# A change to a kernel

A Trainium2 kernel in Tile. Each change is traced through the code before it is run; then its result is given, and at the end why.

## The inputs

From the reference program:

~~~python
D_MODEL = 1024
BATCH = 1
SEQ = 2048
DEPTH = 1
N_GROUPS = 4
GROUP_WIDTH = D_MODEL // N_GROUPS
HEADS_PER_GROUP = 4
HEAD_DIM = GROUP_WIDTH // HEADS_PER_GROUP
DIFF_QK_DIM = HEAD_DIM // 2
D_FF = 4 * D_MODEL
CHUNK = 64
Q_BLOCK = 128
CONV_WIDTH = 4
NORM_EPS = 1e-6
IN_WIDTHS = (GROUP_WIDTH,) * 4 + (GROUP_WIDTH,) * 3 + (GROUP_WIDTH,) * 4 + (HEADS_PER_GROUP,) + (GROUP_WIDTH,) * 4 + (HEADS_PER_GROUP,) * 2
IN_COLS = 15 * GROUP_WIDTH + 3 * HEADS_PER_GROUP
kernel_name = "hybrid_parallel_groups_hgrn2_diff_fox_mlstm"
_drawn_inputs = setup_inputs
def setup_inputs(seed: int = 0) -> dict:
    key = jax.random.key(seed)
    ks = jax.random.split(key, 24)
    D, G, H, L = D_MODEL, GROUP_WIDTH, HEADS_PER_GROUP, DEPTH
    nrm = jax.random.normal
    f32 = jnp.float32
    return {
        "x": nrm(ks[0], (BATCH, SEQ, D), f32),
        "c": nrm(ks[1], (BATCH, D), f32),
        "w_ada": nrm(ks[2], (L, D, 6 * D), f32) * 0.5 * D ** -0.5,
        "b_ada": 0.01 * nrm(ks[3], (L, 6 * D), f32),
        "norm_mix_gain": 1.0 + 0.05 * nrm(ks[4], (L, D), f32),
        "norm_ff_gain": 1.0 + 0.05 * nrm(ks[5], (L, D), f32),
        "w_in": nrm(ks[6], (L, D, IN_COLS), f32) * D ** -0.5,
        "w_out": nrm(ks[7], (L, D, D), f32) * D ** -0.5,
        "hg_lb_logits": 0.5 * nrm(ks[8], (L, G), f32),
        "hg_norm_gain": 1.0 + 0.05 * nrm(ks[9], (L, HEAD_DIM), f32),
        "diff_qn_gain": 1.0 + 0.05 * nrm(ks[10], (L, DIFF_QK_DIM), f32),
        "diff_kn_gain": 1.0 + 0.05 * nrm(ks[11], (L, DIFF_QK_DIM), f32),
        "diff_lambda": 0.1 * nrm(ks[12], (L, 4, DIFF_QK_DIM), f32),
        "diff_sub_gain": 1.0 + 0.05 * nrm(ks[13], (L, HEAD_DIM), f32),
        "fox_qn_gain": 1.0 + 0.05 * nrm(ks[14], (L, HEAD_DIM), f32),
        "fox_kn_gain": 1.0 + 0.05 * nrm(ks[15], (L, HEAD_DIM), f32),
        "fox_f_bias": jnp.linspace(1.0, 4.0, H, dtype=f32)[None, :] + 0.01 * nrm(ks[16], (L, H), f32),
        "mlstm_conv": nrm(ks[17], (L, CONV_WIDTH, 2 * G), f32) * CONV_WIDTH ** -0.5,
        "mlstm_i_bias": 0.01 * nrm(ks[18], (L, H), f32),
        "mlstm_f_bias": jnp.linspace(3.0, 6.0, H, dtype=f32)[None, :] + 0.01 * nrm(ks[19], (L, H), f32),
        "w_ff1": nrm(ks[20], (L, D, D_FF), f32) * D ** -0.5,
        "w_ff2": nrm(ks[21], (L, D_FF, D), f32) * D_FF ** -0.5,
    }
def setup_inputs(seed=0):
    import zlib
    import numpy as np
    out = dict(_drawn_inputs(seed))
    spreads = {}
    factors = {'b_ada': 3.581,
     'norm_mix_gain': 4.061,
     'hg_norm_gain': 8.0,
     'diff_qn_gain': 8.0,
     'diff_kn_gain': 8.0,
     'diff_lambda': 5.894,
     'diff_sub_gain': 36.481,
     'fox_qn_gain': 21.798,
     'fox_kn_gain': 23.573,
     'mlstm_i_bias': 200.0,
     'norm_ff_gain': 8.0,
     'mlstm_conv': 3.647}
    for name, (base, spread) in spreads.items():
        noise = np.random.default_rng([zlib.crc32(name.encode()), seed]).standard_normal(out[name].shape)
        drawn = base * np.exp(spread * noise) if base else spread * noise
        out[name] = __import__('jax').numpy.asarray(drawn.astype(out[name].dtype))
    for name, factor in factors.items():
        out[name] = (out[name] * factor).astype(out[name].dtype)
    return out
~~~

## The kernel

This version passes the check below. Parts that the changes do not touch are left out, as marked.

~~~python
from collections import deque
from contextlib import ExitStack
import concourse.bass as bass
import concourse.tile as tile
from concourse import mybir
from concourse._compat import with_exitstack
from concourse.masks import make_identity
F32 = mybir.dt.float32
F32R = mybir.dt.float32r
BF16 = mybir.dt.bfloat16
U8 = mybir.dt.uint8
AF = mybir.ActivationFunctionType
ALU = mybir.AluOpType
AX = mybir.AxisListType
PSUM = bass.MemoryType.PSUM
DRAM = bass.MemoryType.DRAM
P = 128
S = 2048
D = 1024
KT = D // P
H = 4
G = 256
HD = 64
DQ = 32
DFF = 4096
CT = 512
NC = S // CT
TB = CT // P
EPS = 1e-6
BIG = 1e30
XMIN = -41.5
LAM_INIT = 0.2
SLOPES = [2.0 ** (-8.0 * (h + 1) / H) for h in range(H)]
O_HQ, O_HF, O_HI, O_HG = 0, 256, 512, 768
O_DQ, O_DK, O_DV = 1024, 1280, 1536
O_FQ, O_FK, O_FV, O_FG, O_FF = 1792, 2048, 2304, 2560, 2816
O_MQ, O_MK, O_MV, O_MO, O_MI = 2820, 3076, 3332, 3588, 3844
WCOLS = 268
class Slots:
    def __init__(self, tiles, name=""):
        self.tiles = list(tiles)
        self.free_ = deque(range(len(self.tiles)))
        self.name = name
        self.low = len(self.tiles)
    def get(self):
        if not self.free_:
            raise RuntimeError(f"no slot left in {self.name}")
        i = self.free_.popleft()
        self.low = min(self.low, len(self.free_))
        return i
    def put(self, *idx):
        self.free_.extend(idx)
    def __getitem__(self, i):
        return self.tiles[i]
@with_exitstack
def hybrid_block(ctx: ExitStack, tc: tile.TileContext, a: dict, out: bass.AP, dbg: dict):
    nc = tc.nc
    cnt = [0]
    def nm(s):
        cnt[0] += 1
        return f"{s}_{cnt[0]}"
    def f32(ap):
        return ap.bitcast(F32)
    nc.scalar.preload_act_table_set("natural_log_exp_and_others")
    cp = ctx.enter_context(tc.tile_pool(name="const", bufs=1))
    sm = ctx.enter_context(tc.tile_pool(name="small", bufs=2))
    wp = ctx.enter_context(tc.tile_pool(name="weights", bufs=1))
    dr = ctx.enter_context(tc.tile_pool(name="scratch", bufs=1, space=DRAM))
    pp = ctx.enter_context(tc.tile_pool(name="psum", bufs=1, space=PSUM))
    ap = ctx.enter_context(tc.tile_pool(name="arena", bufs=1))
    NFA, NFB, NLS, NST, KST = dbg.get("mem", (18, 18, 12, 4, 2))
    AR = ap.tile([P, (28 + NLS) * 512], F32R, name="AR")
    LW = NFA * 512 + NFB * 520
    AF_ = ap.tile([P, max(LW + NST * KST * WCOLS, 17408)], F32, name="AF")
    hTh = AR[:, 0:4096].rearrange("p (k t) -> p k t", k=KT)
    hTl = AR[:, 4096:8192].rearrange("p (k t) -> p k t", k=KT)
    def cutup(arena, w0, n, w):
        return Slots([arena[:, w0 + i * w:w0 + (i + 1) * w] for i in range(n)])
    LQ = 8192 + NLS * 512
    LS = cutup(AR, 8192, NLS, CT)
    QS = cutup(AR, LQ, 4, CT)
    TS = cutup(AR, LQ + 2048, 4, CT)
    KS = cutup(AR, LQ + 4096, 4, CT)
    FA = cutup(AF_, 0, NFA, CT)
    FB = cutup(AF_, NFA * 512, NFB, 520)
    raws = cutup(AF_, LW, NST, KST * WCOLS)
    tw = [LW - 4 * 520]
    def setup_tile(p, n):
        w = tw[0]
        tw[0] += n
        assert tw[0] <= LW
        return AF_[:p, w:w + n]
    banks = [pp.tile([P, 512], F32, name=f"bank{i}") for i in range(8)]
    rings = dbg.get("st", (2, 2, 1, 3, 0))
    psl = {}
    for tag, n, b in zip("STODR", rings, (sum(rings[:i]) for i in range(5))):
        psl[tag] = Slots(banks[b:b + n]) if n else psl["D"]
    psl["O"] = Slots([b[:, i * 256:(i + 1) * 256] for b in psl["O"].tiles for i in range(2)])
    def ps(tag):
        s = psl[tag]
        i = s.get()
        s.put(i)
        return s[i]
    def small(shape, tag, bufs=2, dtype=F32):
        return sm.tile(shape, dtype, tag=tag, name=nm(tag), bufs=bufs)
    ident = cp.tile([P, P], F32, name="ident")
    make_identity(nc, ident)
    identb = cp.tile([P, P], BF16, name="identb")
    nc.gpsimd.tensor_copy(identb, ident)
    ones = cp.tile([P, P], F32, name="ones")
    nc.vector.memset(ones, 1.0)
    rows1 = setup_tile(64, P)
    rows2 = setup_tile(32, P)
    cols = cp.tile([P, 96], F32, name="cols")
    R_C, R_G1, R_B, R_G2, R_FQ, R_FK, R_DQ, R_DK, R_SUB, R_HG, R_LB, R_CV = 0, 8, 16, 64, 72, 73, 74, 75, 76, 77, 78, 80
    def col(r):
        return cols[:, r:r + 1]
    nc.sync.dma_start(rows1[R_C:R_C + 8], a["c"].rearrange("o (r p) -> (o r) p", p=P))
    nc.sync.dma_start(rows1[R_G1:R_G1 + 8], a["norm_mix_gain"].rearrange("o (r p) -> (o r) p", p=P))
    nc.sync.dma_start(rows1[R_B:R_B + 48], a["b_ada"].rearrange("o (r p) -> (o r) p", p=P))
    pst = ps("R")
    nc.tensor.transpose(pst[:, :64], rows1, ident[:64, :64])
    nc.vector.tensor_copy(cols[:, 0:64], pst[:, :64])
    cact = cp.tile([P, KT], F32, name="cact")
    ce = setup_tile(P, KT)
    nc.scalar.activation(ce, cols[:, R_C:R_C + 8], AF.Exp, scale=-1.0)
    nc.vector.tensor_scalar_add(ce, ce, 1.0)
    nc.vector.reciprocal(ce, ce)
    nc.vector.tensor_mul(cact, cols[:, R_C:R_C + 8], ce)
    whi = Slots([wp.tile([P, KT, WCOLS], F32R, name=f"whi{i}") for i in range(2)])
    wlo = Slots([wp.tile([P, KT, WCOLS], F32R, name=f"wlo{i}") for i in range(2)])
    def ring(s):
        i = s.get()
        s.put(i)
        return s[i]
    def soon(key):
        return tc.high_priority(dbg.get("soon", {"b": 100}).get(key, 0))
    def split_w(r, h, l, e=None):
        if (e or dbg.get("hi", "act")) == "act":
            nc.scalar.activation(h, r, AF.Copy)
        else:
            nc.vector.tensor_copy(h, r)
        nc.gpsimd.tensor_tensor(l, r, f32(h), ALU.subtract)
    def load_w(pieces, n, stage=raws):
        h, l = ring(whi), ring(wlo)
        step = stage[0].shape[1] // n
        for k0 in range(0, KT, step):
            ks = slice(k0, k0 + step)
            r = ring(stage)[:, :step * n].rearrange("p (k n) -> p k n", k=step)
            for c0, src in pieces:
                w = src.shape[-1]
                nc.sync.dma_start(r[:, :, c0:c0 + w], src[k0 * P:(k0 + step) * P].rearrange("(k p) n -> p k n", p=P))
            split_w(r, h[:, ks, :n], l[:, ks, :n])
        return h, l
    w_in = a["w_in"][0]
    w_ada = a["w_ada"][0]
    mod = cp.tile([P, 48], F32, name="mod")
    cact32 = setup_tile(P, KT * 32).rearrange("p (k n) -> p k n", n=32)
    nc.vector.tensor_copy(cact32, cact.unsqueeze(2).broadcast_to([P, KT, 32]))
    sel = cp.tile([P, 1], F32, name="sel")
    nc.vector.tensor_reduce(sel, ident.rearrange("p (q n) -> p q n", n=32)[:, :, 0], AX.X, ALU.add)
    def ada_first(g):
        po = ps("S")
        for k in range(KT):
            t = ring(FA)
            (nc.sync, nc.scalar)[k % 2].dma_start(t, w_ada[k * P:(k + 1) * P, g * 512:(g + 1) * 512])
            q = k % 4
            nc.tensor.matmul(po[q * 32:(q + 1) * 32, :], cact32[:, k, :], t, start=(k < 4), stop=(k >= 4))
        r = ring(FA)
        nc.vector.tensor_copy(r, po)
        pm = ps("T")
        for j in range(4):
            nc.tensor.matmul(pm[:, j:j + 1], r[:, j * P:(j + 1) * P], sel, start=True, stop=True)
        nc.vector.tensor_add(mod[:, 4 * g:4 * g + 4], pm[:, 0:4], cols[:, R_B + 4 * g:R_B + 4 * g + 4])
    def ada(b, acc, raw):
        for u in range(4):
            r = raw[u % 2].rearrange("p (k n) -> p k n", k=2)
            nc.sync.dma_start(r, w_ada[u * 256:(u + 1) * 256, b * G:(b + 1) * G].rearrange("(k p) n -> p k n", p=P))
            for k in range(2):
                ck = cact[:, u * 2 + k:u * 2 + k + 1]
                if u == 0 and k == 0:
                    nc.vector.tensor_scalar_mul(acc, r[:, k], ck)
                else:
                    nc.vector.scalar_tensor_tensor(acc, r[:, k], ck, acc, ALU.mult, ALU.add)
        pm = ps("R")
        for j in range(2):
            nc.tensor.matmul(pm[:, j:j + 1], acc[:, j * P:(j + 1) * P], ones[:, 0:1], start=True, stop=True)
        nc.vector.tensor_add(mod[:, 2 * b:2 * b + 2], pm[:, 0:2], cols[:, R_B + 2 * b:R_B + 2 * b + 2])
    def mod_gain(dst, g, s, k0=0, k1=KT):
        nc.vector.tensor_scalar_add(dst[:, k0:k1], mod[:, s + k0:s + k1], 1.0)
        nc.vector.tensor_mul(dst[:, k0:k1], dst[:, k0:k1], cols[:, g + k0:g + k1])
    def newton(o, ss, inv_n, n):
        ms = small([P, 32], "nw_ms")[:, :n]
        nc.vector.tensor_scalar(ms, ss, inv_n, EPS, ALU.mult, ALU.add)
        y = small([P, 32], "nw_y")[:, :n]
        nc.scalar.activation(y, ms, AF.Ln)
        nc.scalar.activation(y, y, AF.Exp, scale=-0.5)
        t = small([P, 32], "nw_t")[:, :n]
        nc.vector.tensor_mul(t, y, y)
        nc.vector.scalar_tensor_tensor(t, t, -0.5, ms, ALU.mult, ALU.mult)
        nc.vector.scalar_tensor_tensor(o, t, 1.5, y, ALU.add, ALU.mult)
    def prep_load(c):
        xs = []
        for tb in range(TB):
            pair = [FB.get(), FB.get()]
            xs.append(pair)
            t0 = c * CT + tb * P
            for u in range(2):
                nc.sync.dma_start(FB[pair[u]][:, :512], a["x"][0, t0:t0 + P, u * 512:(u + 1) * 512])
        return xs
    def prep_norm(xs):
        ss = small([P, TB], "pss")
        for tb, pair in enumerate(xs):
            s2 = small([P, 2], "pss2", 4)
            for u in range(2):
                nc.scalar.activation(ring(KS), FB[pair[u]][:, :512], AF.Square, accum_out=s2[:, u:u + 1])
            nc.vector.tensor_add(ss[:, tb:tb + 1], s2[:, 0:1], s2[:, 1:2])
        r = small([P, TB], "prs")
        newton(r, ss, 1.0 / D, TB)
        for tb, pair in enumerate(xs):
            for u in range(2):
                x = FB[pair[u]][:, :512]
                nc.vector.tensor_scalar_mul(x, x, r[:, tb:tb + 1])
    ada_first(0)
    ada_first(2)
    x0 = prep_load(0)
    A1 = cp.tile([P, KT], F32, name="A1")
    A2 = cp.tile([P, KT], F32, name="A2")
    W0 = load_w([(0, w_in[:, O_FK:O_FK + G])], G)
    mod_gain(A1, R_G1, 8, 0, 4)
    ada_first(1)
    ada_first(3)
    mod_gain(A1, R_G1, 8, 4, 8)
    prep_norm(x0)
    def halves_d(n, rows):
        return [[dr.tile([rows, CT], F32, name=f"{n}{c}_{u}") for u in range(2)] for c in range(NC)]
    qA_d, kA_d = halves_d("qA", 2 * P), halves_d("kA", 2 * P)
    qB_d, kB_d = halves_d("qB", 2 * 66), halves_d("kB", 2 * 66)
    qD_d, kD_d = halves_d("qD", 4 * 97), halves_d("kD", 4 * 97)
    h2h_d = [[dr.tile([P, CT], F32, name=f"h2h{c}_{k}") for k in range(KT)] for c in range(NC)]
    h2l_d = [[dr.tile([P, CT], F32, name=f"h2l{c}_{k}") for k in range(KT)] for c in range(NC)]
    hh_d = [dr.tile([P, KT, CT], F32, name=f"hh{c}") for c in range(NC)]
    hl_d = [dr.tile([P, KT, CT], F32, name=f"hl{c}") for c in range(NC)]
    sg_d = [[dr.tile([P, CT], F32, name=f"sg{c}_{j}") for j in range(2)] for c in range(NC)]
    x1_d = [dr.tile([P, D], F32, name=f"x1_{t}") for t in range(S // P)]
    vF_d = [dr.tile([CT, H, P], F32, name=f"vF{c}") for c in range(NC)]
    vD_d = [dr.tile([CT, H, P], F32, name=f"vD{c}") for c in range(NC)]
    yh_d = [[dr.tile([P, CT], F32, name=f"yh{c}_{k}") for k in range(KT)] for c in range(NC)]
    yl_d = [[dr.tile([P, CT], F32, name=f"yl{c}_{k}") for k in range(KT)] for c in range(NC)]
    nc.sync.dma_start(rows2[0:8], a["norm_ff_gain"].rearrange("o (r p) -> (o r) p", p=P))
    for r, n, w in ((R_FQ, "fox_qn_gain", 64), (R_FK, "fox_kn_gain", 64), (R_DQ, "diff_qn_gain", 32),
                    (R_DK, "diff_kn_gain", 32), (R_SUB, "diff_sub_gain", 64), (R_HG, "hg_norm_gain", 64)):
        nc.sync.dma_start(rows2[r - 64:r - 63, :].rearrange("o (i w) -> o i w", w=w),
                          a[n].unsqueeze(1).broadcast_to([1, P // w, w]))
    nc.sync.dma_start(rows2[R_LB - 64:R_LB - 62], a["hg_lb_logits"].rearrange("o (r p) -> (o r) p", p=P))
    nc.sync.dma_start(rows2[R_CV - 64:R_CV - 48], a["mlstm_conv"].rearrange("o j (r p) -> (o j r) p", p=P))
    brow = setup_tile(1, 12)
    nc.sync.dma_start(brow[:, 0:4], a["fox_f_bias"])
    nc.sync.dma_start(brow[:, 4:8], a["mlstm_i_bias"])
    nc.sync.dma_start(brow[:, 8:12], a["mlstm_f_bias"])
    lrow = setup_tile(1, 4 * DQ).rearrange("o (u d) -> o u d", d=DQ)
    nc.sync.dma_start(lrow, a["diff_lambda"])
    pst = ps("T")
    nc.tensor.transpose(pst[:, :32], rows2, ident[:32, :32])
    nc.vector.tensor_copy(cols[:, 64:96], pst[:, :32])
    for r, n, w in ((R_FQ, 2, 64), (R_DQ, 2, 32)):
        perm = setup_tile(32, P)
        nc.vector.tensor_copy(perm.rearrange("p (w i) -> p i w", w=w), rows2.rearrange("p (i w) -> p i w", w=w))
        pst = ps("T")
        nc.tensor.transpose(pst[:, :32], perm, ident[:32, :32])
        nc.vector.tensor_copy(cols[:, r:r + n], pst[:, r - 64:r - 64 + n])
    lbt = setup_tile(P, 2)
    nc.vector.tensor_sub(lbt, cols[:, R_LB:R_LB + 2], cols[:, R_LB:R_LB + 2])
    lbe = setup_tile(P, 2)
    nc.scalar.activation(lbe, lbt, AF.Exp)
    lbp = setup_tile(P, 2)
    nc.vector.reciprocal(lbp, lbe)
    nc.vector.tensor_mul(lbp, lbp, lbe)
    lb = cp.tile([P, 2], F32, name="lb")
    nc.vector.tensor_sub(lb, lbp, lbp)
    omlb = cp.tile([P, 2], F32, name="omlb")
    nc.vector.tensor_scalar(omlb, lb, -1.0, 1.0, ALU.mult, ALU.add)
    nomlb = cp.tile([P, 2], F32, name="nomlb")
    nc.vector.tensor_scalar_mul(nomlb, omlb, -1.0)
    gfq = cp.tile([P, 1], F32, name="gfq")
    nc.vector.tensor_scalar_mul(gfq, col(R_FQ), HD ** -0.5)
    gdq = cp.tile([P, 1], F32, name="gdq")
    nc.vector.tensor_scalar_mul(gdq, col(R_DQ), DQ ** -0.5)
    gsub = cp.tile([P, 1], F32, name="gsub")
    nc.vector.tensor_scalar_mul(gsub, col(R_SUB), 1.0 - LAM_INIT)
    lpr = setup_tile(1, 2 * DQ).rearrange("o (u d) -> o u d", d=DQ)
    lr4 = lrow.rearrange("o (u w) d -> o u w d", w=2)
    nc.vector.tensor_tensor(lpr, lr4[:, :, 0, :], lr4[:, :, 1, :], ALU.mult)
    lse = setup_tile(1, 2)
    nc.vector.tensor_reduce(lse, lpr, AX.X, ALU.add)
    nc.scalar.activation(lse, lse, AF.Exp)
    brow2 = setup_tile(1, 14)
    nc.vector.tensor_copy(brow2[:, 0:12], brow)
    nc.vector.tensor_sub(brow2[:, 12:13], lse[:, 1:2], lse[:, 0:1])
    nc.vector.tensor_scalar_add(brow2[:, 12:13], brow2[:, 12:13], -LAM_INIT)
    nc.vector.memset(brow2[:, 13:14], 0.0)
    pst = ps("T")
    nc.tensor.matmul(pst[:, :14], ones[0:1, :], brow2, start=True, stop=True)
    bcs = cp.tile([P, 14], F32, name="bcs")
    nc.vector.tensor_copy(bcs, pst[:, :14])
    nlam = bcs[:, 12:13]
    triu = cp.tile([P, P], F32, name="triu")
    nc.gpsimd.affine_select(triu, ones, pattern=[[1, P]], compare_op=ALU.is_ge, fill=0.0, base=0,
                            channel_multiplier=-1)
    elast = cp.tile([P, P], F32, name="elast")
    nc.gpsimd.affine_select(elast, ones, pattern=[[0, P]], compare_op=ALU.is_ge, fill=0.0, base=-(P - 1),
                            channel_multiplier=1)
    bones = cp.tile([P, P], F32, name="bones")
    nc.vector.memset(bones, 0.0)
    nc.vector.memset(bones[0:64, 0:64], 1.0)
    nc.vector.memset(bones[64:128, 64:128], 1.0)
    zer = setup_tile(P, P)
    nc.vector.memset(zer, 0.0)
    tmpm = setup_tile(P, P)
    nc.gpsimd.affine_select(tmpm, zer, pattern=[[-1, P]], compare_op=ALU.is_ge, fill=-BIG, base=0,
                            channel_multiplier=1)
    maskn = cp.tile([P, P], BF16, name="maskn")
    nc.gpsimd.tensor_copy(maskn, tmpm)
    tmpm2 = setup_tile(P, P)
    nc.gpsimd.affine_select(tmpm2, zer, pattern=[[1, P]], compare_op=ALU.is_ge, fill=BIG, base=0,
                            channel_multiplier=-1)
    maskp = cp.tile([P, P], BF16, name="maskp")
    nc.gpsimd.tensor_copy(maskp, tmpm2)
    NR = H * TB
    blk = cp.tile([NR, TB], F32, name="blk")
    nc.vector.tensor_reduce(blk, ident[:NR, :NR].rearrange("p (h b) -> p b h", b=TB), AX.X, ALU.add)
    hsel = cp.tile([NR, H], F32, name="hsel")
    nc.vector.tensor_reduce(hsel, ident[:NR, :NR].rearrange("p (h b) -> p h b", b=TB), AX.X, ALU.add)
    lmask = {}
    lms = [setup_tile(P, 64) for _ in range(2)]
    lm1s = setup_tile(P, 64)
    nc.vector.memset(lm1s, 1.0)
    for m in (1, 2, 4, 8, 16):
        nb = P // (2 * m)
        t1, t2, t3 = (t.rearrange("p (b m) -> p b m", m=m) for t in (lm1s, *lms))
        nc.gpsimd.affine_select(t2, t1, pattern=[[-2 * m, nb], [0, m]], compare_op=ALU.is_ge, fill=0.0, base=0,
                                channel_multiplier=1)
        nc.gpsimd.affine_select(t3, t2, pattern=[[2 * m, nb], [0, m]], compare_op=ALU.is_ge, fill=0.0, base=m - 1,
                                channel_multiplier=-1)
        lm = cp.tile([P, 64], U8, name=f"lmask{m}")
        nc.gpsimd.tensor_copy(lm, lms[1])
        lmask[m] = lm
    def positions():
        for c in range(NC):
            pi_, pr = FA[0][0:1, :].bitcast(mybir.dt.int32), FA[1 + c % 2][0:1, :]
            nc.gpsimd.iota(pi_, pattern=[[1, CT]], base=c * CT, channel_multiplier=0)
            nc.vector.tensor_copy(pr, pi_)
            for u in range(2):
                nc.sync.dma_start(kD_d[c][u][384:388, :].rearrange("(o g) t -> o g t", o=1),
                                  pr.unsqueeze(1).broadcast_to([1, H, CT]))
        negr = AF_[0:1, 3 * 512:7 * 512]
        nc.vector.memset(negr, -1.0)
        slr = AF_[0:1, 7 * 512:15 * 512]
        for h in range(H):
            nc.vector.memset(slr[:, h * 1024:(h + 1) * 1024], SLOPES[h])
        for c in range(NC):
            for u in range(2):
                nc.sync.dma_start(qB_d[c][u][P:P + 4, :].rearrange("(o g) t -> o (g t)", o=1), negr)
                nc.sync.dma_start(qD_d[c][u][384:388, :].rearrange("(o g) t -> o (g t)", o=1),
                                  slr[:, u * 2048:(u + 1) * 2048])
    if True:
        cst, hst = [], []
        for j in range(2):
            cst.append(small([P, 65], f"cst{j}"))
            hst.append(small([P, HD], f"hst{j}"))
            nc.vector.memset(cst[j], 0.0)
            nc.vector.memset(hst[j], 0.0)
        halo = cp.tile([P, 4, 3], F32, name="halo")
        nc.vector.memset(halo, 0.0)
        fsum = cp.tile([H, 1], F32, name="fsum")
        nc.vector.memset(fsum, 0.0)
        mprev = small([P, H], "mprev", 3)
        nc.vector.memset(mprev, 0.0)
        mstate = [mprev]
        gz = [None] * NC
        def store_y(k, c, src, scale=None):
            hi, lo = ring(KS), ring(KS)
            if scale is None:
                nc.scalar.activation(hi, src, AF.Copy)
                nc.vector.tensor_sub(lo, src, f32(hi))
            else:
                nc.scalar.activation(hi, src, AF.Copy, scale=scale)
                nc.vector.scalar_tensor_tensor(lo, src, scale, f32(hi), ALU.mult, ALU.subtract)
            nc.sync.dma_start(yh_d[c][k], f32(hi))
            nc.sync.dma_start(yl_d[c][k], f32(lo))
            if "yT" in dbg:
                nc.sync.dma_start(dbg["yT"][k * P:(k + 1) * P, c * CT:(c + 1) * CT], f32(hi))
        def dense_cm(W, j):
            h, l = W
            o = ps("D")
            for k in range(KT):
                wh = h[:, k, j * P:(j + 1) * P]
                nc.tensor.matmul(o, wh, hTh[:, k, :], start=(k == 0), stop=False)
                nc.tensor.matmul(o, wh, hTl[:, k, :], start=False, stop=False)
                nc.tensor.matmul(o, l[:, k, j * P:(j + 1) * P], hTh[:, k, :], start=False, stop=(k == KT - 1))
            return o
        def dense_tm(W, tb, n, hT=(hTh, hTl)):
            h, l = W
            hTh, hTl = hT
            o = ps("D")
            t = slice(tb * P, (tb + 1) * P)
            for k in range(KT):
                nc.tensor.matmul(o[:, :n], hTh[:, k, t], h[:, k, :n], start=(k == 0), stop=False)
                nc.tensor.matmul(o[:, :n], hTh[:, k, t], l[:, k, :n], start=False, stop=False)
                nc.tensor.matmul(o[:, :n], hTl[:, k, t], h[:, k, :n], start=False, stop=(k == KT - 1))
            return o
        def win(c0, n=256):
            return load_w([(0, w_in[:, c0:c0 + n])], n)
        def sigmoid(o, x):
            if x.space == PSUM:
                nc.vector.tensor_scalar_max(o, x, XMIN)
            else:
                nc.gpsimd.tensor_scalar(o, x, BIG, XMIN, ALU.min, ALU.max)
            nc.scalar.activation(o, o, AF.Exp, scale=-1.0)
            nc.scalar.activation(o, o, AF.Ln, bias=1.0)
            nc.scalar.activation(o, o, AF.Exp, scale=-1.0)
        def logsig(o, x, n):
            e = small([P, n], f"lsg{n}")
            nc.vector.tensor_scalar_max(e, x, XMIN)
            nc.scalar.activation(e, e, AF.Exp, scale=-1.0)
            nc.scalar.activation(e, e, AF.Ln, bias=1.0)
            nc.vector.scalar_tensor_tensor(o, e, -1.0, x, ALU.mult, ALU.min)
        def tok(i, w):
            return FB[i][:, :TB * w].rearrange("p (b w) -> p b w", w=w)
        def rotate(xs, k, pt):
            o = ps(pt)
            for tb in range(TB):
                nc.tensor.transpose(o[:, tb * P:(tb + 1) * P], FB[xs[tb][k // 4]][:, (k % 4) * P:(k % 4 + 1) * P], ident)
            return o
        def modulate(o, hi, lo, g, sh):
            f = FB.get()
            with soon("b"):
                nc.scalar.activation(FB[f][:, :512], o, AF.Identity, scale=g, bias=sh)
            nc.vector.tensor_copy(hi, FB[f][:, :512])
            nc.gpsimd.tensor_tensor(lo, FB[f][:, :512], f32(hi), ALU.subtract)
            FB.put(f)
        def prep(c, xs):
            for k in range(KT):
                o = rotate(xs, k, "R" if c else "DDDSSTTD"[k])
                modulate(o, hTh[:, k, :], hTl[:, k, :], A1[:, k:k + 1], mod[:, k:k + 1])
                if k % 2 == 1:
                    yield
            for pair in xs:
                FB.put(*pair)
            for u in range(2):
                us = slice(u * 4, u * 4 + 4)
                nc.sync.dma_start(hh_d[c][:, us], f32(hTh[:, us]))
                nc.sync.dma_start(hl_d[c][:, us], f32(hTl[:, us]))
        def dense_norm(c0, gw, st, W=None):
            W = W or win(c0)
            ng = G // gw
            st["z"] = z = [FB.get(), FB.get()]
            st["ss"] = ss = small([P, TB, ng], f"qss{gw}")
            for tb in range(TB):
                o = dense_tm(W, tb, G)
                zz = FB[z[tb // 2]][:, (tb % 2) * G:(tb % 2 + 1) * G]
                with soon("b"):
                    nc.scalar.activation(zz, o[:, :G], AF.Copy)
                sq = FB.get()
                nc.scalar.activation(FB[sq][:, :G], zz, AF.Square)
                nc.vector.tensor_reduce(ss[:, tb, :], FB[sq][:, :G].rearrange("p (g w) -> p g w", w=gw), AX.X, ALU.add)
                FB.put(sq)
                yield
        def normed(st, gw, each):
            z, ss = st["z"], st["ss"]
            ng = G // gw
            hg = ng // 2
            r = small([P, TB, ng], f"qrs{gw}")
            newton(r.rearrange("p t g -> p (t g)"), ss.rearrange("p t g -> p (t g)"), 1.0 / gw, TB * ng)
            for u in range(2):
                g = slice(u * hg, (u + 1) * hg)
                zr = FB.get()
                for i in range(2):
                    zz = FB[z[i]][:, :CT].rearrange("p (b g w) -> p b g w", b=2, w=gw)[:, :, g, :]
                    nc.gpsimd.tensor_tensor(FB[zr][:, i * G:(i + 1) * G].rearrange("p (b w g) -> p b g w", b=2, w=gw), zz,
                                            r[:, 2 * i:2 * i + 2, g].unsqueeze(3).broadcast_to([P, 2, hg, gw]), ALU.mult)
                yield
                o = ps("R")
                for tb in range(TB):
                    nc.tensor.transpose(o[:, tb * P:(tb + 1) * P], tok(zr, P)[:, tb], ident)
                each(u, o)
                FB.put(zr)
                yield
            FB.put(*z)
        def split(o, gain):
            hi, lo = ring(KS), ring(KS)
            with soon("b"):
                nc.scalar.activation(hi, o, AF.Copy, scale=gain)
                nc.vector.scalar_tensor_tensor(lo, o, gain, f32(hi), ALU.mult, ALU.subtract)
            return f32(hi), f32(lo)
        def values(c, W, n, dst):
            for tb in range(TB):
                o = dense_tm(W, tb, n)
                v = ring(KS).rearrange("p (h w) -> p h w", h=H)
                src = o[:, :G].rearrange("p (h w) -> p h w", h=H)
                with soon("b"):
                    nc.scalar.activation(v[:, :, 0:HD], src, AF.Copy)
                    nc.vector.tensor_sub(v[:, :, HD:P], src, f32(v[:, :, 0:HD]))
                nc.sync.dma_start(dst[tb * P:(tb + 1) * P], f32(v))
                if n > G:
                    nc.vector.tensor_add(gz[c][:, tb, :], o[:, G:G + 12], bcs[:, 0:12])
                yield
        def load_tile(t, s):
            nc.sync.dma_start(f32(t)[:s.shape[0], :], s)
        def of_head(t, c, h, n):
            return t[c][h // n].rearrange("(q n) t -> q n t", n=n)[:, h % n, :]
        def load_head(c, srcs):
            res = []
            for cc in range(c + 1):
                row = []
                for kind, s in srcs(cc):
                    i = LS.get()
                    if kind == "v":
                        nc.sync.dma_start(f32(LS[i]).rearrange("p (b w) -> p b w", w=P),
                                          s.rearrange("(b p) w -> p b w", p=P))
                    else:
                        load_tile(LS[i], s)
                    row.append(i)
                res.append(row)
            return res
        def scores(mm, tbg, z):
            width = (tbg + 1) * P
            n = -(-width // CT)
            pl = []
            st = small([P, NC + 1], "att_m", 4)
            for p in range(n):
                w = min(CT, width - p * CT)
                o = ps("S")
                diag = p == n - 1
                for i, (lh, rh) in enumerate(mm):
                    nc.tensor.matmul(o[:, :w], lh, rh(p)[:, :w], start=(i == 0),
                                     stop=(i == len(mm) - 1 and not diag))
                if diag:
                    nc.tensor.matmul(o[:, w - P:w], identb, maskn, start=False, stop=True)
                e = FA.get()
                with soon("sc"):
                    nc.vector.tensor_scalar(FA[e][:, :w], o[:, :w], -1.0, 3.0e38, ALU.mult, ALU.min,
                                            accum_out=st[:, p:p + 1])
                pl.append((e, w))
            mx = st[:, 0:1]
            if n > 1:
                mx = st[:, NC:NC + 1]
                nc.vector.tensor_reduce(mx, st[:, 0:n], AX.X, ALU.min)
                sz = small([P, NC], "att_z", 4)
            for p, (e, w) in enumerate(pl):
                nc.scalar.activation(FA[e][:, :w], FA[e][:, :w], AF.Exp, scale=-1.0, bias=mx,
                                     accum_out=sz[:, p:p + 1] if n > 1 else z)
            if n > 1:
                nc.vector.tensor_reduce(z, sz[:, 0:n], AX.X, ALU.add)
            return pl
        def inverse(zc):
# ... lines 557 to 610 left out
        def fox_rot(c, dk, st):
            def each(u, o):
                hi, lo = split(o, col(R_FK) if dk else gfq)
                A, B = (kA_d, kB_d) if dk else (qA_d, qB_d)
                nc.sync.dma_start(A[c][u][0:P], hi)
                nc.sync.dma_start(A[c][u][P:2 * P], hi if dk else lo)
                nc.sync.dma_start(B[c][u][0:P], lo if dk else hi)
            yield from normed(st, HD, each)
        def fox_values(c):
            gz[c] = small([P, TB, 12], "gz", NC)
            W = load_w([(0, w_in[:, O_FV:O_FV + G]), (G, w_in[:, O_FF:O_FF + 4]), (G + 4, w_in[:, O_MI:O_MI + 8])], 268)
            yield from values(c, W, 268, vF_d[c])
# ... lines 623 to 643 left out
        def fox_gate(c):
            W = win(O_FG)
            for j in range(2):
                sg = FB.get()
                sigmoid(FB[sg][:, :CT], dense_cm(W, j))
                nc.sync.dma_start(sg_d[c][j], FB[sg][:, :CT])
                FB.put(sg)
                yield
        def fox_attn(c):
            oT = [FA.get(), FA.get()]
            zc = small([P, H * TB], "att_zc", 3)
            for h in range(H):
# ... lines 656 to 660 left out
                for j2 in range(2):
                    J = 2 * c + j2
# ... lines 663 to 685 left out
        def diff_rot(c, dk, st):
            def each(u, o):
                hi, lo = split(o, col(R_DK) if dk else gdq)
                d = (kD_d if dk else qD_d)[c][u]
                for i, part in enumerate((hi, hi, lo) if dk else (hi, lo, hi)):
                    nc.sync.dma_start(d[i * P:(i + 1) * P], part)
            yield from normed(st, DQ, each)
        def diff_attn(c):
            oT = [FA.get(), FA.get()]
            zc = small([P, H * TB], "att_zc", 3)
            for h in range(H):
                q = [QS.get(), QS.get()]
                load_tile(QS[q[0]], of_head(qD_d, c, 2 * h, 4))
                load_tile(QS[q[1]], of_head(qD_d, c, 2 * h + 1, 4))
                kv = load_head(c, lambda cc: (("k", of_head(kD_d, cc, 2 * h, 4)), ("k", of_head(kD_d, cc, 2 * h + 1, 4)),
                                              ("v", vD_d[cc][:, h, :])))
                for j2 in range(2):
                    J = 2 * c + j2
# ... lines 704 to 755 left out
        def new_state(state, pc, w, dec):
            sl = FB.get()
            res = [state[0]]
            for tb in range(TB):
                new = FB[sl][:, tb * w:(tb + 1) * w] if tb < TB - 1 else small([P, w], state[1])
                nc.vector.scalar_tensor_tensor(new, res[tb], dec[:, tb:tb + 1], pc[:, tb * w:(tb + 1) * w], ALU.mult,
                                               ALU.add)
                res.append(new)
            return res, sl
        def outer(l, r, w):
            pc = ps("R")
            for tb in range(TB):
                for e in range(2):
                    b = e * HD
                    nc.tensor.matmul(pc[b:b + HD, tb * w:(tb + 1) * w], FB[l][:, tb * P + b:tb * P + b + HD], r(tb)[:, e],
                                     start=True, stop=True)
            return pc
        def win2(c0, c1):
            return load_w([(0, w_in[:, c0:c0 + P]), (P, w_in[:, c1:c1 + P])], G)
# ... lines 775 to 821 left out
        def mlstm_dense(c, j, st):
            W = win2(O_MQ + j * P, O_MK + j * P)
# ... lines 824 to 835 left out
            W = win2(O_MV + j * P, O_MO + j * P)
# ... lines 837 to 881 left out
            def vd(tb):
                return tok(vv, 130)[:, tb].rearrange("p (h w) -> p h w", w=65)
# ... lines 884 to 941 left out
        def hgrn_dense(c, j, st):
            W = win2(O_HF + j * P, O_HQ + j * P)
# ... lines 944 to 950 left out
            W = win2(O_HI + j * P, O_HG + j * P)
# ... lines 952 to 958 left out
        def hgrn(c, j, st):
# ... lines 960 to 1002 left out
                def halves(i, how="p (c b w m) -> p w c b m"):
                    x = FB[i][:, :CT].rearrange(how, w=2, m=m, b=nb)
                    return x[:, 0], x[:, 1]
# ... lines 1006 to 1015 left out
            for ms in ((1, 2), (4, 8), (16, 32), (64,)):
# ... lines 1017 to 1020 left out
                for m, pe in zip(ms, pes):
                    for e in range(2):
                        A = tok(at[e], P)
# ... lines 1024 to 1037 left out
            def vt(tb):
                return tok(vv, P)[:, tb].rearrange("p (h w) -> p h w", w=HD)
# ... lines 1040 to 1071 left out
        def gate_rows(s, dst):
            for u in range(2):
                dg = FB.get()
                o = ps("R")
                for k in range(4):
                    d = FB[dg][:, k * P:(k + 1) * P]
                    nc.vector.tensor_scalar_mul(d, ident, mod[:, s + 4 * u + k:s + 4 * u + k + 1])
                    nc.tensor.matmul(o[:, k * P:(k + 1) * P], ones, d, start=True, stop=True)
                nc.scalar.activation(dst[u], o, AF.Copy)
                FB.put(dg)
        def w_out_dense(c, st, u):
            if u == 0:
                if attn_done[0] == NC:
                    hts.reverse()
                st["h"] = hts[0]
# ... lines 1087 to 1099 left out
            for n in range(2):
                W = load_w([(0, a["w_out"][0][:, u * 512 + n * G:u * 512 + (n + 1) * G])], G)
# ... lines 1102 to 1113 left out
        def second_norm(c, st):
# ... lines 1115 to 1124 left out
            for pair in xs:
                FB.put(*pair)
        qkv_done = [[False, False] for _ in range(NC)]
        attn_done = [0]
        SH2 = 24
        hts = [(hTh, hTl), tuple(AR[:, 8192 + 4096 * i:12288 + 4096 * i].rearrange("p (k t) -> p k t", k=KT)
                                 for i in range(2))]
        def weave(*gens):
            gens = [[g, n, 0.0] for g, n in gens if g is not None]
            while gens:
                e = min(gens, key=lambda e: e[2])
                try:
                    next(e[0])
                except StopIteration:
                    gens.remove(e)
                    continue
                e[2] += 1 / e[1]
                yield
        def then(gen, what):
            yield from gen
            what()
        def with_ada(gen, n):
            for i, _ in enumerate(gen):
                if 2 <= i < 2 + n:
                    b = next(ada_blocks, None)
                    if b is not None:
                        f = [FB.get() for _ in range(3)]
                        ada(b, FB[f[0]][:, :G], [FB[q][:, :512] for q in f[1:]])
                        FB.put(*f)
                yield
        ada_blocks = iter(range(8, 24))
        left = []
        def strand_b():
            rest = None
            xs = x0
            for c in range(NC):
                yield from weave((prep(c, xs), 4), (rest, 4))
                fk, fq, dk, dq = {}, {}, {}, {}
# ... lines 1163 to 1170 left out
                yield from weave((values(c, win(O_DV), G, vD_d[c]), 4), (diff_rot(c, True, dk), 4))
                if c + 1 < NC:
                    xs = prep_load(c + 1)
                yield from dense_norm(O_DQ, DQ, dq)
                if c + 1 < NC:
                    prep_norm(xs)
                rest = then(diff_rot(c, False, dq), lambda c=c: qkv_done[c].__setitem__(1, True))
            w, nrest = 0, 4
            for c in range(NC):
                for u in range(4):
                    us = slice(u * 2, u * 2 + 2)
                    nc.sync.dma_start(f32(hTh[:, us]), hh_d[c][:, us])
                    nc.sync.dma_start(f32(hTl[:, us]), hl_d[c][:, us])
                for dense, tail, j in ((mlstm_dense, mlstm, 0), (mlstm_dense, mlstm, 1), (hgrn_dense, hgrn, 0),
# ... lines 1185 to 1187 left out
                    rest, nrest = with_ada(tail(c, j, st), 2), 8 if tail is mlstm else 8
                while w < attn_done[0] and w < c or c == NC - 1 and w < NC:
                    while attn_done[0] <= w:
                        yield "wait"
# ... lines 1192 to 1197 left out
        def strand_a():
            for c in range(NC):
                while not qkv_done[c][0]:
                    yield "wait"
                yield from fox_attn(c)
                while not qkv_done[c][1]:
                    yield "wait"
                yield from diff_attn(c)
                attn_done[0] = c + 1
# ... lines 1207 to 1228 left out
    HT = S // 2
    HB = HT // P
# ... lines 1231 to 1240 left out
    X = Slots([AF_[:, 6144 + 1024 * i:7168 + 1024 * i] for i in range(3)])
    acc = AF_[:, 9216:9216 + HB * D].rearrange("p (t n) -> p t n", n=D)
    NB = DFF // G
    ring1 = Slots(banks[5:8])
    ring2 = Slots(banks[0:5])
    def v2(t):
        return t.rearrange("p k n -> p (k n)")[:, :2 * D].rearrange("p (k n) -> p k n", k=2)
    def load_w2(b):
        h, l = ring(whi), ring(wlo)
        for u in range(2):
            r = ring(stage)
            nc.sync.dma_start(r, a["w_ff2"][0][b * G + u * P:b * G + (u + 1) * P, :])
            split_w(r, v2(h)[:, u], v2(l)[:, u])
        return v2(h), v2(l)
# ... lines 1255 to 1322 left out
_INS = ["x", "c", "w_ada", "b_ada", "norm_mix_gain", "norm_ff_gain", "w_in", "w_out", "hg_lb_logits", "hg_norm_gain",
        "diff_qn_gain", "diff_kn_gain", "diff_lambda", "diff_sub_gain", "fox_qn_gain", "fox_kn_gain", "fox_f_bias",
        "mlstm_conv", "mlstm_i_bias", "mlstm_f_bias", "w_ff1", "w_ff2"]
def kernel(**inputs):
# ... lines 1327 to 1331 left out
    for n in _INS:
        v = np.ascontiguousarray(inputs[n])
        arrays[f"in_{n}"] = v
        args[n] = nc.dram_tensor(f"in_{n}", v.shape, mybir.dt.from_np(v.dtype), kind="ExternalInput").ap()
    out = nc.dram_tensor("out_0", (1, S, D), F32, kind="ExternalOutput").ap()
# ... lines 1337 to 1341 left out
~~~

## The check

Each version is built for the chip and then run in the instruction-level simulator with its race detector on. The run must end, and the outputs must be finite and agree with the reference within bounds. A version can fail by a data race, a semaphore race, a deadlock, NaN or inf, wrong values, a read of memory that it has not written, or a refusal by the build. The simulator fills memory that was never written with NaN and refuses most reads of bytes that still belong to an earlier tile. Tile gives a tile its slot at its first write; tiles of one tag take their slots in the order in which the code first writes them, while other ready work may be reordered; a deadlock over slots is found when the kernel is built. The race detector takes semaphore waits and drains, with what follows from them, as order. Queue order serves between TensorE's matmuls and transposes, except in the row-tile case below; on another engine it does not order a compute instruction's write after an earlier compute instruction's read, whatever the distance. It also counts as data races, when nothing orders them, two engines on one PSUM bank and 32-partition quadrant, reads included; two matmuls from different row tiles of one tiling mode into one bank and quadrant; and two Pool instructions in which different Q7 cores both read or both write the same 16 partitions, the cores being counted from each operand's start partition. A wait on an engine's compute instruction covers its earlier compute instructions. Most reads of SBUF or PSUM bytes last written under another tensor's name are refused, padding included.

## Change 1, to the kernel above

~~~diff
--- before.py
+++ after.py
@@ -22,6 +22,7 @@
 G = 256
 HD = 64
 DQ = 32
+DR = 112
 DFF = 4096
 CT = 512
 NC = S // CT
@@ -236,7 +237,7 @@
         return [[dr.tile([rows, CT], F32, name=f"{n}{c}_{u}") for u in range(2)] for c in range(NC)]
     qA_d, kA_d = halves_d("qA", 2 * P), halves_d("kA", 2 * P)
     qB_d, kB_d = halves_d("qB", 2 * 66), halves_d("kB", 2 * 66)
-    qD_d, kD_d = halves_d("qD", 4 * 97), halves_d("kD", 4 * 97)
+    qD_d, kD_d = halves_d("qD", 4 * DR), halves_d("kD", 4 * DR)
     h2h_d = [[dr.tile([P, CT], F32, name=f"h2h{c}_{k}") for k in range(KT)] for c in range(NC)]
     h2l_d = [[dr.tile([P, CT], F32, name=f"h2l{c}_{k}") for k in range(KT)] for c in range(NC)]
     hh_d = [dr.tile([P, KT, CT], F32, name=f"hh{c}") for c in range(NC)]
@@ -353,6 +354,12 @@
             for u in range(2):
                 nc.sync.dma_start(kD_d[c][u][384:388, :].rearrange("(o g) t -> o g t", o=1),
                                   pr.unsqueeze(1).broadcast_to([1, H, CT]))
+        pad = FA[15][0:4 * (DR - 97), :]
+        nc.vector.memset(pad, 0.0)
+        for c in range(NC):
+            for u in range(2):
+                nc.sync.dma_start(kD_d[c][u][388:4 * DR, :], pad)
+                nc.sync.dma_start(qD_d[c][u][388:4 * DR, :], pad)
         negr = AF_[0:1, 3 * 512:7 * 512]
         nc.vector.memset(negr, -1.0)
         slr = AF_[0:1, 7 * 512:15 * 512]
~~~

### Trace

1. Hunks in order:
 - Hunk 1 adds `DR = 112`.
 - Hunk 2 changes the DRAM tiles `qD_d` and `kD_d` from 4*97 = 388 rows to 4*112 = 448 rows of 512 fp32. There are 8 tiles of each name.
 - Hunk 3, in `positions()`, adds `pad = FA[15][0:60, :]`, one VectorE memset of it, and 16 SP-queue DMAs that copy it to rows 388:448 of each tile.

2. Who consumes the row count? `of_head` does `t[c][h // n].rearrange("(q n) t -> q n t", n=n)[:, h % n, :]`. With n=4, 448/4 gives q = 112 exactly; it was 97. Head row q sits at DRAM row 4q + h%4. For h%4 = 0 the rows are 0, 4, ..., 384, 388, ..., 444; for h%4 = 3 they are 3, ..., 387, 391, ..., 447. The first 97 entries keep their former addresses, so the meaning of operand rows 0..96 is unchanged.

3. Is every row written before the load? `diff_rot` writes `d[i * P:(i + 1) * P]` for i = 0, 1, 2, which is rows 0..383. `positions` writes 384:388 in kD (positions) and in qD (slopes). The new DMAs write 388:448, which is 60 rows. Both loops run c = 0..3 and u = 0..1: first (0,0), middle (2,0), last (3,1). Coverage is 384 + 4 + 60 = 448, with no gap and no overlap. A `diff_attn` load in chunk c reads cc = 0..c, all of them covered.

4. Shapes of the new DMA: the destination is [60, 512] and `pad` is [4*(112-97), 512] = [60, 512]. Both are F32 and contiguous within rows. The pad starts at partition 0, the memset is SBUF fp32 on VectorE, and no PSUM is involved. Each DMA has few descriptors, 60 rows of 2 KiB, far below the 65,535 per engine that the Trainium skill gives in "DMA: Bandwidth & Descriptors". The operands are legal.

5. Does `FA[15]` collide with other scratch in `positions`? `cutup(AF_, 0, NFA, CT)` with NFA = 18 puts slot 15 at columns 7680..8191. `FA[0]`, `FA[1]` and `FA[2]` cover 0..1535, `negr` covers 1536..3583, and `slr` covers 7*512 = 3584 to 15*512 = 7680, exclusive. The pad begins exactly where `slr` ends, so they are disjoint. `setup_tile` starts at LW - 2080 = 18576 - 2080 = 16496, also clear. `raws` starts at LW, further still.

6. Earlier and later owners of slot 15: `ada_first` draws 9 ring slots per call, 36 in four calls, so slot 15 held w_ada data or a result row. The memset is a write after those DMAs and TensorE reads through the same `AF_` tile, where Tile follows overlapping accesses and places the waits. A later `FA.get()` that hands out 15 produces a write after the pad DMAs' reads, and gets its wait the same way. Could a live holder be clobbered, since `positions` bypasses `get`? The call site is in left-out lines. After 36 draws the deque is back at 0, 1, ..., so `FA.get()` gives 0 and 1 first, and the old `positions` already overwrites 0 through 14. A caller that held only 15..17 cannot be ruled out from print alone, but the printed users of `FA.get()` are the attention routines. They need `positions` output in diff and would hold low slots first.

7. Destination in SBUF: `load_tile` uses `f32(t)[:s.shape[0], :]`, now partitions 0..111 of `QS` or `LS`, whose slots have 128 partitions. Rows 97..111 of a slot were formerly left with older data. They now receive zeros under the same tensor `AR`, in a slot the loader owns by `get`. No printed line stores anything in those partitions beside a head tile, and the fox loads fill up to 128 rows of the same slots.

8. What do the matmuls read? The slices of the diff matmuls lie in left-out lines of `diff_attn`, which no hunk alters. A slice of 97 rows reads as before. A slice of all 112 would add 0*0 in fifteen products, finite and null. Both sides are zero, so neither case changes a score.

9. DRAM ordering: the pad writes and the strided head loads touch the same DRAM tile, and Tile tracks that read after write, as for rows 384:388. Completion uses the full DMA semaphore counts that Tile generates. The writes 384:388 and 388:448 are disjoint, so their mutual order is immaterial. No pool slot or tag is added, so no new slot wait can form a cycle. SBUF and PSUM totals do not move; DRAM grows by 16 * 60 * 2 KiB.

10. Weighing: no fault was found. The riskiest new access is the head load of rows 97..111, which would be NaN if unwritten; `nc.sync.dma_start(kD_d[c][u][388:4 * DR, :], pad)` and its qD twin close it. The remaining doubt is the unseen call site and the unseen matmul slices. The forecast is a pass.

Verdict before the run: it passes the check (chance of passing: 94 in 100).

### Result

The version passed the check. It also gave the right result on a Trainium2 chip.

## Why change 1 passed

A near version produced NaN or inf:

~~~text
NonfiniteError: kD0_0_300 has 7680 nan elements, 13.392857142857142%
~~~

From that version to this one:

~~~diff
--- before.py
+++ after.py
@@ -355,4 +355,10 @@
                 nc.sync.dma_start(kD_d[c][u][384:388, :].rearrange("(o g) t -> o g t", o=1),
                                   pr.unsqueeze(1).broadcast_to([1, H, CT]))
+        pad = FA[15][0:4 * (DR - 97), :]
+        nc.vector.memset(pad, 0.0)
+        for c in range(NC):
+            for u in range(2):
+                nc.sync.dma_start(kD_d[c][u][388:4 * DR, :], pad)
+                nc.sync.dma_start(qD_d[c][u][388:4 * DR, :], pad)
         negr = AF_[0:1, 3 * 512:7 * 512]
         nc.vector.memset(negr, -1.0)
~~~

The risk is the row growth itself. `halves_d("kD", 4 * DR)` makes each tile 448 rows, and `of_head` with n=4 makes every head view 112 rows, of which `load_tile` copies all. `diff_rot` fills rows 0..383 and the old `positions` DMAs fill 384:388, so rows 388..447 need a writer. The line that supplies it is `nc.sync.dma_start(kD_d[c][u][388:4 * DR, :], pad)` with its qD twin, over c = 0..3 and u = 0..1, after `nc.vector.memset(pad, 0.0)`.

The near version lacks exactly these lines. Its message reports 7680 NaN elements, 13.39 percent, in `kD0_0_300`: 7680 = 15*512, and the total it implies is 57344 = 112*512. That is one head view, with its rows 97..111 unwritten. The qD tiles had the same gap; no run names them.

The source of the zeros is safe as well: `FA[15]` is columns 7680..8191, and `slr` ends at 7680. Head rows 0..96 keep their DRAM addresses, because row q still lies at 4q + h%4. The rule is that every byte a DMA reads must have been written; it comes from the check's NaN fill and the message, not from a skill page. The chip run also gave the right result.

The trace in hindsight. The forecast was right. Step 3 decided it, with coverage 384 + 4 + 60 = 448, and step 2 gave the 112-row view that the near message confirms. Step 6 left open whether a caller holds slot 15, since the call of `positions` is not printed; the pass shows no harm there. Step 8 rested on the left-out matmul slices of `diff_attn`; the pass shows that the result stays within bounds, but not whether they read 97 or 112 rows.

To carry over. When a DRAM scratch tile gains rows and its readers take their row count from its shape, count the writers' rows against the new total and check that the fill's source is disjoint from the neighbouring scratch.
